# A change to a kernel

A Trainium2 kernel in Tile. Each change is traced through the code before it is run; then its result is given, and at the end why.

## The inputs

From the reference program:

~~~python
D_MODEL = 1024
BATCH = 1
SEQ = 2048
DEPTH = 1
CHUNK = 64
Q_BLOCK = 128
MEM_LEN = 256
EPS = 1e-6
MLA_HEADS = 4
MLA_Q_RANK = 256
MLA_KV_RANK = 128
MLA_NOPE = 64
MLA_ROPE = 32
MLA_V = 128
ROPE_THETA = 10000.0
FOX_HEADS = 4
FOX_DIM = 64
CHK_HEADS = 4
CHK_DIM = 64
CHK_LEFT = 8
BAND = (CHK_LEFT + 1) * CHUNK
REL_MAX = 128
REL_SIZE = (CHUNK - 1) + REL_MAX + 1
A_WIDTH = MLA_HEADS * MLA_V
B_WIDTH = FOX_HEADS * FOX_DIM
C_WIDTH = CHK_HEADS * CHK_DIM
MIX_WIDTH = A_WIDTH + B_WIDTH + C_WIDTH
IN_SIZES = (MLA_Q_RANK, MLA_KV_RANK, MLA_ROPE,
            B_WIDTH, B_WIDTH, B_WIDTH, FOX_HEADS,
            C_WIDTH, C_WIDTH, C_WIDTH)
IN_WIDTH = sum(IN_SIZES)
IN_SPLIT_POINTS = tuple(int(v) for v in np.cumsum(IN_SIZES)[:-1])
CROSS_HEADS = 4
CROSS_DIM = 128
CROSS_WIDTH = CROSS_HEADS * CROSS_DIM
FFN_HIDDEN = ((-(-(8 * D_MODEL) // 3) + 255) // 256) * 256
kernel_name = 'hybrid_mla_fox_chunkrel_block'
_drawn_inputs = setup_inputs
def setup_inputs(seed: int = 0) -> dict:
    key = jax.random.key(seed)
    ks = jax.random.split(key, 24)
    def nrm(k, shape, fan_in):
        return jax.random.normal(k, shape, jnp.float32) * (fan_in ** -0.5)
    def gain(k, shape):
        return 1.0 + 0.05 * jax.random.normal(k, shape, jnp.float32)
    L = DEPTH
    return {
        'x': jax.random.normal(ks[0], (BATCH, SEQ, D_MODEL), jnp.float32),
        'mem': jax.random.normal(ks[1], (BATCH, MEM_LEN, D_MODEL), jnp.float32),
        'norm_mix': gain(ks[2], (L, D_MODEL)),
        'w_in': nrm(ks[3], (L, D_MODEL, IN_WIDTH), D_MODEL),
        'q_norm': gain(ks[4], (L, MLA_Q_RANK)),
        'w_uq': nrm(ks[5], (L, MLA_Q_RANK, MLA_HEADS * (MLA_NOPE + MLA_ROPE)), MLA_Q_RANK),
        'kv_norm': gain(ks[6], (L, MLA_KV_RANK)),
        'w_ukv': nrm(ks[7], (L, MLA_KV_RANK, MLA_HEADS * (MLA_NOPE + MLA_V)), MLA_KV_RANK),
        'f_bias': jax.random.uniform(ks[8], (L, FOX_HEADS), jnp.float32, minval=1.0, maxval=4.0),
        'rel_bias': 0.3 * jax.random.normal(ks[9], (L, CHK_HEADS, REL_SIZE), jnp.float32),
        'out_norm': gain(ks[10], (L, MIX_WIDTH)),
        'w_o': nrm(ks[11], (L, MIX_WIDTH, D_MODEL), MIX_WIDTH),
        'norm_cross': gain(ks[12], (L, D_MODEL)),
        'norm_mem': gain(ks[13], (L, D_MODEL)),
        'w_cq': nrm(ks[14], (L, D_MODEL, CROSS_WIDTH), D_MODEL),
        'w_ckv': nrm(ks[15], (L, D_MODEL, 2 * CROSS_WIDTH), D_MODEL),
        'w_co': nrm(ks[16], (L, CROSS_WIDTH, D_MODEL), CROSS_WIDTH),
        'norm_ffn': gain(ks[17], (L, D_MODEL)),
        'w_gu': nrm(ks[18], (L, D_MODEL, 2 * FFN_HIDDEN), D_MODEL),
        'w_down': nrm(ks[19], (L, FFN_HIDDEN, D_MODEL), FFN_HIDDEN),
        'final_norm': gain(ks[20], (D_MODEL,)),
    }
def setup_inputs(seed=0):
    import zlib
    import numpy as np
    out = dict(_drawn_inputs(seed))
    spreads = {}
    factors = {'norm_cross': 8.0, 'norm_mem': 8.0, 'norm_ffn': 8.0}
    for name, (base, spread) in spreads.items():
        noise = np.random.default_rng([zlib.crc32(name.encode()), seed]).standard_normal(out[name].shape)
        drawn = base * np.exp(spread * noise) if base else spread * noise
        out[name] = jnp.asarray(drawn.astype(out[name].dtype))
    for name, factor in factors.items():
        out[name] = (out[name] * factor).astype(out[name].dtype)
    return out
~~~

## The kernel

This version passes the check below. Parts that the changes do not touch are left out, as marked.

~~~python
from contextlib import ExitStack
import concourse.bass as bass
import concourse.tile as tile
from concourse import mybir
from concourse.masks import make_identity
from concourse._compat import with_exitstack
F32 = mybir.dt.float32
F32R = mybir.dt.float32r
BF16 = mybir.dt.bfloat16
AF = mybir.ActivationFunctionType
ALU = mybir.AluOpType
PSUM = bass.MemoryType.PSUM
P = 128
S = 2048
D = 1024
KT = D // P
MEM = 256
EPS = 1e-6
NCH = 4
CH = 512
# ... lines 21 to 27 left out
def kernel_body(ctx: ExitStack, tc: tile.TileContext, a: dict, out: bass.AP, dbg=None):
    nc = tc.nc
    dbg = dbg or {}
    def f32(ap):
        return ap.bitcast(F32)
    def pool(es, name, **k):
        return es.enter_context(tc.tile_pool(name=name, bufs=1, reuse_waits="tile", **k))
# ... lines 35 to 38 left out
    s_mqn = [[scratch([2, P, CH], f"s_mqn{m}_{c}") for c in range(NCH)] for m in range(2)]
    s_mqr = [scratch([2, P, CH], f"s_mqr{c}") for c in range(NCH)]
    s_mk = [[scratch([2, P, CH], f"s_mk{m}_{c}") for c in range(NCH)] for m in range(2)]
    s_kpe = [scratch([2, 32, CH], f"s_kpe{c}") for c in range(NCH)]
    s_mv = [scratch([2, CH, 512], f"s_mv{c}") for c in range(NCH)]
    s_qk = [[scratch([2, P, CH], f"s_qk{m}_{c}") for c in range(NCH)] for m in range(8)]
    s_fcv = [scratch([CH, 8, P], f"s_fcv{c}") for c in range(NCH)]
    s_cum = scratch([2, 2, 4, 16, P], "s_cum")
    s_ck = scratch([2, P, 4, MEM], "s_ck")
    s_cv = scratch([2, P, 2, 512], "s_cv")
    s_y = [scratch([CH, D], f"s_y{c}") for c in range(NCH)]
    s_x2 = [scratch([CH, D], f"s_x2_{c}") for c in range(NCH)]
    s_x3 = [scratch([CH, D], f"s_x3_{c}") for c in range(NCH)]
    s_h2 = [scratch([CH, D], f"s_h2_{c}") for c in range(NCH)]
    s_h3 = [scratch([CH, D], f"s_h3_{c}") for c in range(NCH)]
    s_g = [[scratch([P, HALF], f"s_g{i}_{f}") for f in range(NF)] for i in range(2)]
    nc.scalar.preload_act_table_set("natural_log_exp_and_others")
    const = pool(ctx, "const")
    sp = pool(ctx, "small")
    ident = const.tile([P, P], F32, name="ident")
    make_identity(nc, ident)
    ident2 = const.tile([P, 64], F32, name="ident2")
    nc.vector.tensor_add(ident2, ident[:, 0:64], ident[:, 64:128])
    mask_d = const.tile([P, CH], F32, name="mask_d")
    nc.gpsimd.memset(mask_d, 0.0)
    nc.gpsimd.affine_select(out=mask_d[:, CH - P:CH], in_=mask_d[:, CH - P:CH], pattern=[[-1, P]],
                            compare_op=ALU.is_ge, fill=BIG, base=0, channel_multiplier=1)
    gains = const.tile([P, 48], F32, name="gains")
# ... lines 67 to 85 stand in the diff
            seq += [(lh, rh), (lh, rl), (ll, rh)]
        n = len(seq)
        for i, (l, r) in enumerate(seq):
# ... lines 89 to 110 stand in the diff
            nc.vector.tensor_scalar(out=dst[:, lo:hi], in0=src[:, lo:hi], scalar1=rs[:, i:i + 1],
                                    scalar2=nt[:, i:i + 1], op0=ALU.mult, op1=ALU.mult)
    def transpose_split(hts, goff, hpool, ppool, tag, bufs, ptag="tp", pbufs=2):
        steps, r = transpose_steps(hts, goff, hpool, ppool, tag, bufs, ptag, pbufs)
        for f in steps:
            f()
        return r
    def transpose_steps(hts, goff, hpool, ppool, tag, bufs, ptag="tp", pbufs=2):
        hs, ls = [], []
        n = len(hts) * P
        def one(kt):
            ps = ppool.tile([P, CH], F32, name="tr_ps", tag=ptag, bufs=pbufs)
            for t, ht in enumerate(hts):
                nc.tensor.transpose(ps[:, t * P:(t + 1) * P], ht[:, kt * P:(kt + 1) * P], ident)
            g = gains[:, goff + kt:goff + kt + 1]
            th = hpool.tile([P, n], F32R, name="trh", tag=tag + "h", bufs=bufs)
            tl = hpool.tile([P, n], F32R, name="trl", tag=tag + "l", bufs=bufs)
            nc.scalar.mul(th, ps[:, 0:n], g)
            nc.vector.scalar_tensor_tensor(out=tl, in0=ps[:, 0:n], scalar=g, in1=f32(th),
                                           op0=ALU.mult, op1=ALU.subtract)
            hs.append(th)
            ls.append(tl)
        return [lambda kt=kt: one(kt) for kt in range(KT)], (hs, ls)
    def split(raw, hi, lo):
        nc.vector.tensor_copy(hi, raw)
        nc.gpsimd.tensor_sub(lo, raw, f32(hi))
    def split_ps(ps, hi, lo):
        nc.scalar.copy(hi, ps)
        nc.vector.tensor_sub(lo, ps, f32(hi))
    with ExitStack() as es:
        xp = pool(es, "p1x")
        op = pool(es, "p1o")
        hp = pool(es, "p1h")
        wp = pool(es, "p1w")
# ... lines 145 to 189 stand in the diff
        def store2(dst, sh, sl, rows=P):
            nc.sync.dma_start(dst[0], f32(sh[0:rows, :]))
            nc.sync.dma_start(dst[1], f32(sl[0:rows, :]))
        def block0(c, hT, w):
            hh, hl = hT
# ... lines 195 to 212 stand in the diff
            sink = cst[:, c * 4:c * 4 + 4, 1, :]
            kp = op.tile([P, 4, 32], F32, name="kp", tag="kp", bufs=2)
            tab = op.tile([P, 2, CH], F32, name="tab", tag="tab", bufs=1)
            nc.sync.dma_start(tab, a["ropeT"][:, :, c * CH:(c + 1) * CH].rearrange("i p n -> p i n"))
            cT = []
            def rope_k():
                t1 = op.tile([P, 4, 16], F32, name="t1", tag="t1", bufs=2)
                t2 = op.tile([P, 4, 16], F32, name="t2", tag="t2", bufs=2)
                x1, x2 = kr[:, :, 0:16], kr[:, :, 16:32]
# ... lines 222 to 229 left out
            def turn_c(j):
                ps = pp.tile([P, CH], F32, name="cTp", tag="tp", bufs=2)
                for t in range(4):
                    nc.tensor.transpose(ps[:, t * P:(t + 1) * P], cn[t][:, j * P:(j + 1) * P], ident)
                g = gains[:, G_Q + j:G_Q + j + 1]
                th = op.tile([P, CH], F32R, name="cTh", tag=f"cTh{j}", bufs=1)
                tl = op.tile([P, CH], F32R, name="cTl", tag=f"cTl{j}", bufs=1)
                nc.scalar.mul(th, ps, g)
                nc.vector.scalar_tensor_tensor(out=tl, in0=ps, scalar=g, in1=f32(th), op0=ALU.mult, op1=ALU.subtract)
                cT.append((th, tl))
            def turn_k():
                ps = pp.tile([P, CH], F32, name="kpT", tag="tp", bufs=2)
                for t in range(4):
                    nc.tensor.transpose(ps[0:32, t * P:(t + 1) * P], kp[:, t, :], ident)
                sh, sl = stage("kpT")
                split_ps(ps[0:32, :], sh[0:32, :], sl[0:32, :])
                store2(s_kpe[c], sh, sl, 32)
            def queries(m):
                ps = pp.tile([P, CH], F32, name="m2", tag="m2", bufs=3)
                mm3(ps, [((uqh[:, k, m, :], uql[:, k, m, :]), cT[k]) for k in range(2)])
                sh, sl = stage("st")
                split_ps(ps, sh, sl)
                store2(s_mqn[m][c], sh, sl)
            rr = []
            def rope_q():
                for m in range(2):
                    ps = pp.tile([P, CH], F32, name="m2", tag="m2", bufs=3)
                    mm3(ps, [((uqh[:, k, 2 + m, :], uql[:, k, 2 + m, :]), cT[k]) for k in range(2)])
                    r = op.tile([P, CH], F32, name="r", tag=f"r{m}", bufs=1)
                    nc.vector.tensor_mul(r, ps, tab[:, m, :])
                    rr.append(r)
                nc.vector.tensor_add(rr[0], rr[0], rr[1])
            def rope_q2():
                sh, sl = stage("st")
                nc.scalar.copy(sh, rr[0])
                nc.gpsimd.tensor_sub(sl, rr[0], f32(sh))
                store2(s_mqr[c], sh, sl)
            def keys(m):
                ps = pp.tile([P, CH], F32, name="m2", tag="m2", bufs=3)
                mm3(ps, [((ukh[:, m * P:(m + 1) * P], ukl[:, m * P:(m + 1) * P]), cT[2])])
                sh, sl = stage("st")
                split_ps(ps, sh, sl)
                store2(s_mk[m][c], sh, sl)
            def vals(t):
                ts = slice(t * P, (t + 1) * P)
                ps = pp.tile([P, CH], F32, name="m2", tag="m2", bufs=3)
                mm3(ps, [((cT[2][0][:, ts], cT[2][1][:, ts]), (ukh[:, 256:768], ukl[:, 256:768]))])
                sh, sl = stage("st")
                split_ps(ps, sh, sl)
                store2([s_mv[c][i, t * P:(t + 1) * P, :] for i in range(2)], sh, sl)
            return ([rope_k] + [lambda j=j: turn_c(j) for j in range(3)] + [turn_k]
                    + [rope_q, lambda: queries(0), lambda: queries(1), rope_q2]
                    + [lambda m=m: keys(m) for m in range(2)]
                    + [lambda t=t: vals(t) for t in range(4)])
        def block1(c, hT, w, t):
            hh, hl = hT
            ts = slice(t * P, (t + 1) * P)
            ps = pp.tile([P, CH], F32, name="mm", tag="mm", bufs=3)
# ... lines 288 to 295 stand in the diff
            def tile_(m):
                ms = slice(m * P, (m + 1) * P)
# ... lines 298 to 309 stand in the diff
            fp = op
            fb = fp.tile([P, 4], F32, name="fb")
            nc.scalar.dma_start(fb, a["f_bias"].partition_broadcast(P).rearrange("p o f -> p (o f)"))
            wa = fp.tile([P, 420], F32, name="fwa", tag="ck", bufs=2)
            wb = fp.tile([P, 420], F32, name="fwb", tag="ck", bufs=2)
            z, e, u, v = (wa[:, 64 * i:64 * i + 64].rearrange("p (t h) -> p t h", h=4) for i in range(4))
            nc.vector.tensor_add(z, lf, fb.unsqueeze(1).broadcast_to([P, 16, 4]))
            nc.vector.tensor_scalar(out=u, in0=z, scalar1=-1.0, scalar2=None, op0=ALU.mult)
            nc.vector.tensor_tensor(out=v, in0=z, in1=u, op=ALU.min)
            nc.scalar.activation(e, v, AF.Exp)
            nc.vector.tensor_scalar(out=u, in0=e, scalar1=1.0, scalar2=None, op0=ALU.add)
            nc.vector.tensor_scalar(out=v, in0=u, scalar1=-1.0, scalar2=None, op0=ALU.add)
            nc.vector.tensor_sub(v, e, v)
            nc.scalar.activation(e, u, AF.Ln)
            nc.vector.reciprocal(u, u)
            nc.vector.tensor_mul(v, v, u)
# ... lines 326 to 333 stand in the diff
            zf = z.rearrange("p t h -> p (t h)")
            p1 = pp.tile([P, CH], F32, name="fg1", tag="m2", bufs=3)
            nc.tensor.matmul(p1[:, 0:64], tri, zf, start=True, stop=True)
            p2 = pp.tile([P, CH], F32, name="fg2", tag="m2", bufs=3)
            nc.tensor.matmul(p2[:, 0:64], ones, zf, start=True, stop=True)
            nc.vector.tensor_copy(e, p2[:, 0:64].rearrange("p (t h) -> p t h", h=4))
            nc.vector.memset(u[:, 0, :], 0.0)
            for t in range(1, 16):
                nc.vector.tensor_add(u[:, t, :], u[:, t - 1, :], e[:, t - 1, :])
# ... lines 343 to 346 left out
            p3 = pp.tile([P, CH], F32, name="fg3", tag="m2", bufs=3)
            nc.tensor.transpose(p3[0:64, 0:P], v.rearrange("p t h -> p (t h)"), ident)
            ch, cl = wa[0:64, 256:384], wb[0:64, 256:384]
            split_ps(p3[0:64, 0:P], ch.bitcast(F32R), cl.bitcast(F32R))
            for m in range(2):
                for i, x in enumerate((ch, cl)):
                    if m:
                        nc.vector.tensor_scalar(out=x, in0=x, scalar1=-1.0, scalar2=None, op0=ALU.mult)
                    nc.sync.dma_start(s_cum[m, i].rearrange("h t p -> (h t) p"), x)
        def merge(main, side):
            n = len(main)
            for i, f in enumerate(main):
# ... lines 359 to 381 stand in the diff
            merge(b1[4:8] + block23(2, c0, hT[c0], w2), side)
# ... lines 383 to 403 stand in the diff
            ts = slice(t * P, (t + 1) * P)
# ... lines 405 to 411 stand in the diff
        scp = pool(es, "asc")
        ptp = pool(es, "ap")
        bp = pool(es, "ab")
        pp = pool(es, "app", space=PSUM)
        class Unit:
            pass
        def qt(name, tag, bufs):
            p = bp if tag[0] == "c" or tag == "vb" else qp
            return p.tile([P, CH], F32R, name=name, tag=tag, bufs=bufs)
        KV = {}
        def prep(kind, h, g):
            u = Unit()
            u.kind, u.h, u.g = kind, h, g
            if kind == "M":
# ... lines 426 to 428 left out
                hs = slice((h % 2) * 64, (h % 2) * 64 + 64)
                for i, (q, k, v) in enumerate(((u.qa, ka, va), (u.qb, kb, vb))):
                    nc.sync.dma_start(f32(q[0:64, :]), s_mqn[h // 2][g][i, hs, :])
                    nc.sync.dma_start(f32(q[64:96, :]), s_mqr[g][i, h * 32:(h + 1) * 32, :])
                    nc.sync.dma_start(f32(k[0:64, :]), s_mk[h // 2][g][i, hs, :])
# ... lines 434 to 436 left out
                nc.sync.dma_start(f32(u.qa[96:100, :]), s_mask[0:4, :])
                nc.sync.dma_start(f32(ka[96:100, :]), s_mask[4:8, :])
# ... lines 439 to 441 left out
            hs = slice((h % 2) * 64, (h % 2) * 64 + 64)
            qs = [s_qk[m0 + h // 2][g][i, hs, :] for i in range(2)]
            ks = [s_qk[m0 + 2 + h // 2][g][i, hs, :] for i in range(2)]
# ... lines 445 to 469 left out
        BT = {}
        def bias_tab(h):
# ... lines 472 to 474 left out
            nc.scalar.mul(bt, bt, -1.0)
# ... lines 476 to 478 left out
        def scores(u):
            kind, h, g = u.kind, u.h, u.g
            u.p = []
            u.l = sp.tile([P, 4], F32, name="l", tag="l", bufs=4)
            u.w0 = []
            steps = []
            late = []
            def plan(t):
                i = 4 * g + t
                qs = slice(t * P, (t + 1) * P)
# ... lines 489 to 492 left out
                def piece(done, n, first):
                    if first:
# ... lines 495 to 498 left out
                        u.p.append(v.pt)
                        u.w0.append(k0)
                        v.m = sp.tile([P, 4], F32, name="m", tag="m", bufs=8)
                    ps = pp.tile([P, CH], F32, name="s", tag="s", bufs=3)
                    b = 0
                    while b < n:
# ... lines 505 to 507 left out
                        ks = slice(o * P, (o + run) * P)
# ... lines 509 to 516 left out
                        for j, (l, r) in enumerate(seq):
# ... lines 518 to 522 left out
                    if kind == "M":
                        nc.vector.tensor_scalar(out=dst, in0=ps[:, 0:w], scalar1=-MLA_SCALE, scalar2=v.prev,
                                                op0=ALU.mult, op1=ALU.min, accum_out=mo)
                    elif kind == "F" and done + n < nk:
                        nc.vector.tensor_scalar(out=dst, in0=ps[:, 0:w], scalar1=1.0, scalar2=v.prev,
                                                op0=ALU.mult, op1=ALU.min, accum_out=mo)
                    else:
                        b0 = (k0 - (i - 4) + done) * P
                        add = mask_d[:, CH - w:CH] if kind == "F" else BT[h][:, b0:b0 + w]
                        nc.vector.tensor_tensor_reduce(out=dst, in0=ps[:, 0:w], in1=add, scale=1.0,
                                                       scalar=3.0e38 if v.prev is None else v.prev, op0=ALU.add,
                                                       op1=ALU.min, accum_out=mo)
                    v.prev = mo
                def exp():
                    nc.scalar.activation(v.pt[:, 0:nk * P], v.pt[:, 0:nk * P], AF.Exp, bias=v.prev, scale=-1.0,
                                         accum_out=u.l[:, t:t + 1])
                done = 0
                while done < nk:
                    n = min(4 - (k0 + done) % 4, nk - done)
                    cost = (3 if kind == "M" else 2) * max(n, 2) / 4
                    steps.append((cost, lambda done=done, n=n: piece(done, n, done == 0)))
                    done += n
                    if len(steps) > 1 and late:
                        steps.append((0, late.pop()))
                late.append(exp)
            for t in range(4):
                plan(t)
            steps.append((0, late.pop()))
            return steps
        cnt = [0]
        def values(u):
# ... lines 554 to 559 left out
            st = Unit()
# ... lines 561 to 564 left out
            def tr(b):
                t0, t1 = cover(b)
                ps = pp.tile([P, CH], F32, name="tp", tag="tp", bufs=4)
                for t in range(t0, t1):
                    o = (b - u.w0[t]) * P
                    nc.tensor.transpose(ps[:, t * P:(t + 1) * P], u.p[t][:, o:o + P], ident)
                hi = ptp.tile([P, CH], F32R, name="pth", tag="pth", bufs=6)
                lo = ptp.tile([P, CH], F32R, name="ptl", tag="ptl", bufs=6)
# ... lines 573 to 583 left out
            def pv(b):
                hi, lo, cs = pts.pop(b)
                kv = KV[kind, h, b // 4]
                vs = slice((b % 4) * P, (b % 4 + 1) * P)
                if b == blocks[0]:
                    st.ps = pp.tile([P, CH], F32, name="pv", tag="pv", bufs=1)
# ... lines 590 to 596 left out
            def fin():
# ... lines 598 to 601 left out
                ps = pp.tile([P, CH], F32, name="tp", tag="tp", bufs=4)
# ... lines 603 to 612 left out
                c0 = h * P if kind == "M" else (512 if kind == "F" else 768) + h * 64
# ... lines 614 to 638 left out
        held = [o for o in order if o[0] == "C"][-2:]
# ... lines 640 to 645 left out
        for _, s in scores(units[0]):
# ... lines 647 to 668 left out
    with ExitStack() as es:
        xp = pool(es, "ox")
        wp = pool(es, "ow")
        hp = pool(es, "oh")
        rp = pool(es, "or")
        pp = pool(es, "opp", space=PSUM)
        def loadw(src, tag, bufs, k):
            n = src.shape[1]
            th = wp.tile([P, n], F32R, name="wh_", tag=tag + "h", bufs=bufs)
            tl = wp.tile([P, n], F32R, name="wl_", tag=tag + "l", bufs=bufs)
# ... lines 679 to 683 left out
        def load_wq(k):
            th, tl = wqp.tile([P, 512], F32R, name=f"wqh{k}"), wqp.tile([P, 512], F32R, name=f"wql{k}")
# ... lines 686 to 689 left out
        def load_y(c):
            hts = []
            for t in range(2):
                yt = xp.tile([P, D], F32, name="yt", tag="yt", bufs=3)
                nc.sync.dma_start(yt, s_y[c // 2][(c % 2) * 256 + t * P:(c % 2) * 256 + (t + 1) * P, :])
                ht = xp.tile([P, D], F32, name="yht", tag="ht", bufs=4)
# ... lines 696 to 702 left out
        for c in range(8):
            hh, hl = yT.pop(c)
# ... lines 705 to 712 left out
            for t in range(2):
                ts = slice(t * P, (t + 1) * P)
                r0 = c * 256 + t * P
# ... lines 716 to 720 left out
                    ps = pp.tile([P, CH], F32, name="mm", tag="mm", bufs=6)
# ... lines 722 to 724 left out
                ht = rp.tile([P, D], F32, name="xh", tag="xh", bufs=2)
                rms_rows(xt, [(0, D)], ht, sp)
                nc.scalar.dma_start(s_h2[c // 2][rr, :], ht)
    with ExitStack() as es:
        xp = pool(es, "cx")
        hp = pool(es, "ch")
        ap_ = pool(es, "ca")
        rp = pool(es, "cr")
        wp = pool(es, "cw")
        pp = pool(es, "cpp", space=PSUM)
        def load_x2(c):
            hts = []
            for t in range(4):
                ht = xp.tile([P, D], F32, name="ht", tag="ht", bufs=4)
# ... lines 739 to 743 left out
        def cq(h, xT):
            hs = slice(h * P, (h + 1) * P)
# ... lines 746 to 751 left out
        def soft(h, q):
# ... lines 753 to 756 left out
            for t in range(4):
                ts = slice(t * P, (t + 1) * P)
# ... lines 759 to 763 left out
                nc.scalar.activation(pt[:, t, :], pt[:, t, :], AF.Exp, bias=m[:, t:t + 1], scale=-1.0,
                                     accum_out=l[:, t:t + 1])
# ... lines 766 to 769 left out
        def val(h, pt):
            hs = slice(h * P, (h + 1) * P)
# ... lines 772 to 786 left out
        def outp(c, oT, t):
            ts = slice(t * P, (t + 1) * P)
# ... lines 789 to 796 left out
            ht = rp.tile([P, D], F32, name="xh", tag="xh", bufs=2)
            rs, nt = rms_scale(xt, [(0, D)], ht, sp)
# ... lines 799 to 801 left out
        xT = turn(load_x2(0))
# ... lines 803 to 805 left out
        for k in range(4):
            r = rp.tile([P, D], F32, name="wraw", tag="x3", bufs=3)
            nc.sync.dma_start(r, a["w_co"][0][k * P:(k + 1) * P, :])
            wc.append((wp.tile([P, D], F32R, name=f"wch{k}"), wp.tile([P, D], F32R, name=f"wcl{k}")))
# ... lines 810 to 812 left out
        for c in range(NCH):
            if c + 1 < NCH:
                hts = load_x2(c + 1)
# ... lines 816 to 826 left out
            if c + 1 < NCH:
                xT = turn(hts)
# ... lines 829 to 834 left out
    with ExitStack() as es:
        xp = pool(es, "fx")
        hp = pool(es, "fh")
        wp = pool(es, "fw", side="right")
        gp = pool(es, "fg")
        hp2 = pool(es, "fh2")
        pp = pool(es, "fpp", space=PSUM)
        w_gu = a["w_gu"][0].rearrange("(k p) n -> p k n", p=P)
        def load_h(c):
            hts = []
            for t in range(4):
                ht = xp.tile([P, D], F32, name="ht", tag="ht", bufs=8)
# ... lines 847 to 851 left out
            return tuple(hb.tile([P, CH], F32R, name=f"b{n}_{j}{x}", tag=f"b{n}_{j}{x}", bufs=1) for x in "hl")
# ... lines 853 to 857 left out
        def blocks(h1, h2):
            B = {}
            lo, hi = slice(0, 512), slice(512, 1024)
# ... lines 861 to 870 left out
                    ps = pp.tile([P, CH], F32, name="tp", tag="tp", bufs=2)
# ... lines 872 to 887 left out
        def prep_w(f):
            r = []
            for o in (0, FF):
                x = wp.tile([P, 2, CH], F32, name="graw", tag="graw", bufs=3)
                nc.sync.dma_start(x.rearrange("p i (k n) -> p (i k) n", n=P), w_gu[:, :, o + f * P:o + (f + 1) * P])
                r.append(x)
            a11, a12, a21, a22 = r[0][:, 0, :], r[0][:, 1, :], r[1][:, 0, :], r[1][:, 1, :]
            def ws(name):
                return wp.tile([P, CH], F32, name=name, tag=name, bufs=1)
# ... lines 897 to 902 left out
            for i, x in enumerate((a11, s1, a12, s2, s3, s4, a22)):
                t = tuple(wp.tile([P, CH], F32R, name="aw" + y, tag="aw" + y, bufs=5) for y in "hl")
                split2(x, t, i % 3)
                res.append(t)
            return res
        def block(ps, w, b):
            mm3(ps, [((w[0][:, j * P:(j + 1) * P], w[1][:, j * P:(j + 1) * P]), b[j]) for j in range(4)])
        def gated(half, f, B, after):
            a11, s1, a12, s2, s3, s4, a22 = prep_w(f)
            def acc(name):
                return pp.tile([P, CH], F32, name=name, tag="g", bufs=6)
# ... lines 914 to 917 left out
            nc.scalar.copy(p1, ps)
# ... lines 919 to 922 left out
            nc.scalar.copy(z5, ps)
# ... lines 924 to 955 left out
        for st in stages.values():
            st()
# ... lines 958 to 966 left out
    with ExitStack() as es:
        rp = pool(es, "dr")
        wp = pool(es, "dw")
        gp = pool(es, "dg")
        xp = pool(es, "dx")
        pp = pool(es, "dpp", space=PSUM)
        GRP = 2
        fgain = xp.tile([P, D], F32, name="fgain")
        acc = [xp.tile([P, D], F32, name=f"acc{t}") for t in range(16)]
        def load_f(f):
            g = rp.tile([P, S], F32, name="graw", tag="graw", bufs=2)
            for i in range(2):
                nc.sync.dma_start(g[:, i * HALF:(i + 1) * HALF], s_g[i][f])
            w = rp.tile([P, D], F32, name="draw", tag="draw", bufs=2)
            nc.sync.dma_start(w, a["w_down"][0][f * P:(f + 1) * P, :])
            return g, w
        def split_w(w, eng):
            wh = wp.tile([P, D], F32R, name="wdh", tag="wdh", bufs=4)
            wl = wp.tile([P, D], F32R, name="wdl", tag="wdl", bufs=4)
            nc.vector.tensor_copy(wh, w)
            eng.tensor_sub(wl, w, f32(wh))
            return wh, wl
        def split_c(g, c, eng):
            cs = slice(c * CH, (c + 1) * CH)
            gh = gp.tile([P, CH], F32R, name="gh", tag="gh", bufs=14)
            gl = gp.tile([P, CH], F32R, name="gl", tag="gl", bufs=14)
            nc.scalar.copy(gh, g[:, cs])
            eng.tensor_sub(gl, g[:, cs], f32(gh))
            return gh, gl
        for f0 in range(0, NF, GRP):
            raw = [load_f(f) for f in range(f0, f0 + GRP)]
            engs = (nc.vector, nc.gpsimd) if f0 == 0 else (nc.gpsimd, nc.gpsimd)
            ws = [split_w(w, engs[0]) for _, w in raw]
            gs = [[] for _ in raw]
            for c in range(NCH):
                for i, (g, _) in enumerate(raw):
                    gs[i].append(split_c(g, c, engs[i % 2]))
# ... lines 1004 to 1008 left out
            for t in range(16):
                ts = slice((t % 4) * P, (t % 4 + 1) * P)
                last = f0 + GRP == NF
                if last:
                    ss = sp.tile([P, 2], F32, name="ss", tag="ss", bufs=4)
                    junk = xp.tile([P, 512], BF16, name="junk", tag="junk", bufs=2)
                for n in range(2):
                    ns = slice(n * 512, (n + 1) * 512)
                    ps = pp.tile([P, CH], F32, name="dn", tag="dn", bufs=6)
                    mm3(ps, [((g[t // 4][0][:, ts], g[t // 4][1][:, ts]), (w[0][:, ns], w[1][:, ns])) for g, w in ops])
                    nc.vector.tensor_add(acc[t][:, ns], ps, acc[t][:, ns])
                    if last:
                        nc.scalar.activation(junk, acc[t][:, ns], AF.Square, accum_out=ss[:, n:n + 1])
                if last:
                    v = sp.tile([P, 1], F32, name="v", tag="v", bufs=4)
                    rs = sp.tile([P, 1], F32, name="rs", tag="rs", bufs=4)
                    nt = sp.tile([P, 1], F32, name="nt", tag="nt", bufs=4)
                    nc.vector.tensor_add(v, ss[:, 0:1], ss[:, 1:2])
                    nc.scalar.activation(rs, v, AF.Sqrt, bias=epsc, scale=1.0 / D)
                    nc.vector.tensor_scalar(out=v, in0=v, scalar1=-0.5 / D, scalar2=-0.5 * EPS, op0=ALU.mult,
                                            op1=ALU.add)
                    nc.vector.reciprocal(rs, rs)
                    nc.vector.tensor_scalar(out=nt, in0=rs, scalar1=rs, scalar2=v, op0=ALU.mult, op1=ALU.mult)
                    nc.vector.tensor_scalar(out=rs, in0=nt, scalar1=1.5, scalar2=rs, op0=ALU.add, op1=ALU.mult)
                    ot = xp.tile([P, D], F32, name="ot", tag="ot", bufs=3)
                    for n in range(2):
                        ns = slice(n * 512, (n + 1) * 512)
                        if n == 0 and t < 15:
                            nc.scalar.mul(ot[:, ns], acc[t][:, ns], rs)
                            nc.gpsimd.tensor_mul(ot[:, ns], ot[:, ns], fgain[:, ns])
                        else:
                            nc.vector.scalar_tensor_tensor(out=ot[:, ns], in0=acc[t][:, ns], scalar=rs,
                                                           in1=fgain[:, ns], op0=ALU.mult, op1=ALU.mult)
                        nc.sync.dma_start(out[t * P:(t + 1) * P, ns], ot[:, ns])
_INS = ["x", "mem", "f_bias", "w_o", "w_cq", "w_ckv", "w_co", "norm_ffn", "w_gu", "w_down", "final_norm"]
def _arrays(inputs):
    import numpy as np
    arrays = {n: np.ascontiguousarray(inputs[n]) for n in _INS}
# ... lines 1047 to 1055 stand in the diff
    w = np.asarray(inputs["w_uq"])[0].reshape(256, 4, 96)
    arrays["w_uq"] = np.ascontiguousarray(np.concatenate(
        [w[:, :, 0:64].reshape(256, 256), w[:, :, 64:96].reshape(256, P),
         np.concatenate([w[:, :, 80:96], w[:, :, 64:80]], axis=2).reshape(256, P)], axis=1))
    w = np.asarray(inputs["w_ukv"])[0].reshape(P, 4, 192)
    arrays["w_ukv"] = np.ascontiguousarray(np.concatenate(
        [w[:, :, 0:64].reshape(P, 256), w[:, :, 64:192].reshape(P, 512)], axis=1))
    mask = np.zeros((8, CH), np.float32)
    for r in range(4):
        mask[r, r * P:r * P + 64] = 1.0
        mask[4 + r, r * P + 64:r * P + 128] = -BIG
    arrays["mask_rows"] = mask
    pos = np.arange(S, dtype=np.float32)
    inv = np.float32(10000.0) ** (-np.arange(0, 32, 2, dtype=np.float32) / np.float32(32))
    ang = pos[:, None] * inv[None, :]
    cos, sin = np.cos(ang), np.sin(ang)
    arrays["ropeT"] = np.ascontiguousarray(np.stack(
        [np.tile(np.concatenate([cos.T, cos.T]), (4, 1)), np.tile(np.concatenate([-sin.T, sin.T]), (4, 1))]
    ).astype(np.float32))
    ck = np.stack([cos, sin], axis=1).astype(np.float32).reshape(16, P, 2, 16)
    arrays["ropeK"] = np.ascontiguousarray(ck.transpose(1, 0, 2, 3))
    return arrays
def kernel(**inputs):
    import numpy as np
# ... lines 1080 to 1082 left out
    arrays = _arrays(inputs)
    aps = {n: nc.dram_tensor(f"in_{n}_dram", v.shape, mybir.dt.from_np(v.dtype), kind="ExternalInput").ap()
           for n, v in arrays.items()}
    o = nc.dram_tensor("out_0_dram", (1, S, D), F32, kind="ExternalOutput").ap()
    with tile.TileContext(nc) as tc:
        kernel_body(tc, aps, o[0])
    r = _run(nc, [{f"in_{n}_dram": v for n, v in arrays.items()}], core_ids=[0])
    return r.results[0]["out_0_dram"]
~~~

## The check

Each version is built for the chip and then run in the instruction-level simulator with its race detector on. The run must end, and the outputs must be finite and agree with the reference within bounds. A version can fail by a data race, a semaphore race, a deadlock, NaN or inf, wrong values, a read of memory that it has not written, or a refusal by the build. The simulator fills memory that was never written with NaN and refuses most reads of bytes that still belong to an earlier tile. Tile gives a tile its slot at its first write; tiles of one tag take their slots in the order in which the code first writes them, while other ready work may be reordered; a deadlock over slots is found when the kernel is built. The race detector takes semaphore waits and drains, with what follows from them, as order. Queue order serves between TensorE's matmuls and transposes, except in the row-tile case below; on another engine it does not order a compute instruction's write after an earlier compute instruction's read, whatever the distance. It also counts as data races, when nothing orders them, two engines on one PSUM bank and 32-partition quadrant, reads included; two matmuls from different row tiles of one tiling mode into one bank and quadrant; and two Pool instructions in which different Q7 cores both read or both write the same 16 partitions, the cores being counted from each operand's start partition. A wait on an engine's compute instruction covers its earlier compute instructions. Most reads of SBUF or PSUM bytes last written under another tensor's name are refused, padding included.

## Change 1, to the kernel above

~~~diff
--- before.py
+++ after.py
@@ -67,19 +67,7 @@
     G_MIX, G_OUT, G_CROSS, G_MEM, G_Q, G_KV = 0, 8, 16, 24, 32, 34
     lf = const.tile([P, 16, 4], F32, name="lf")
     s_mask = scratch([8, CH], "s_mask")
-    with ExitStack() as es:
-        g0 = pool(es, "g0", side="right")
-        g0p = pool(es, "g0p", space=PSUM)
-        graw = g0.tile([35, P], F32, name="graw")
-        nc.scalar.dma_start(graw, a["gains"])
-        mrow = g0.tile([8, CH], F32, name="mrow")
-        nc.scalar.dma_start(mrow, a["mask_rows"])
-        mrnd = g0.tile([8, CH], F32R, name="mrnd")
-        nc.gpsimd.tensor_copy(mrnd, mrow)
-        nc.scalar.dma_start(s_mask, f32(mrnd))
-        gps = g0p.tile([P, 48], F32, name="gps")
-        nc.tensor.transpose(gps[:, 0:35], graw, ident[0:35, 0:35])
-        nc.vector.tensor_copy(gains[:, 0:35], gps[:, 0:35])
+    nc.scalar.dma_start(gains[:, 0:35], a["gains"])
     def mm3(ps, pairs, start=True, stop=True):
         seq = []
         for (lh, ll), (rh, rl) in pairs:
@@ -89,22 +77,25 @@
             nc.tensor.matmul(ps, l, r, start=start and i == 0, stop=stop and i == n - 1)
     epsc = const.tile([P, 1], F32, name="epsc")
     nc.vector.memset(epsc, EPS)
-    def rms_scale(src, segs, junk, small):
-        n = len(segs)
-        ss = small.tile([P, 4], F32, name="rms_ss", tag="rms_ss", bufs=4)
-        rs = small.tile([P, 4], F32, name="rms_rs", tag="rms_rs", bufs=4)
-        nt = small.tile([P, 4], F32, name="rms_nt", tag="rms_nt", bufs=4)
-        for i, (lo, hi) in enumerate(segs):
-            nc.scalar.activation(junk[:, lo:hi], src[:, lo:hi], AF.Square, accum_out=ss[:, i:i + 1])
-        for i, (lo, hi) in enumerate(segs):
-            nc.scalar.activation(rs[:, i:i + 1], ss[:, i:i + 1], AF.Ln, bias=epsc, scale=1.0 / (hi - lo))
-            nc.vector.tensor_scalar(out=nt[:, i:i + 1], in0=ss[:, i:i + 1], scalar1=-0.5 / (hi - lo),
-                                    scalar2=-0.5 * EPS, op0=ALU.mult, op1=ALU.add)
+    def rms_newton(ss, sizes):
+        n = len(sizes)
+        rs = sp.tile([P, 4], F32, name="rms_rs", tag="rms_rs", bufs=4)
+        nt = sp.tile([P, 4], F32, name="rms_nt", tag="rms_nt", bufs=4)
+        runs = [(0, n)] if len(set(sizes)) == 1 else [(i, i + 1) for i in range(n)]
+        for i, j in runs:
+            nc.scalar.activation(rs[:, i:j], ss[:, i:j], AF.Ln, bias=epsc, scale=1.0 / sizes[i])
+            nc.vector.tensor_scalar(out=nt[:, i:j], in0=ss[:, i:j], scalar1=-0.5 / sizes[i], scalar2=-0.5 * EPS,
+                                    op0=ALU.mult, op1=ALU.add)
         nc.scalar.activation(rs[:, 0:n], rs[:, 0:n], AF.Exp, scale=-0.5)
         nc.vector.tensor_mul(nt[:, 0:n], nt[:, 0:n], rs[:, 0:n])
         nc.vector.tensor_mul(nt[:, 0:n], nt[:, 0:n], rs[:, 0:n])
         nc.vector.tensor_scalar(out=nt[:, 0:n], in0=nt[:, 0:n], scalar1=1.5, scalar2=None, op0=ALU.add)
         return rs, nt
+    def rms_scale(src, segs, junk, small):
+        ss = small.tile([P, 4], F32, name="rms_ss", tag="rms_ss", bufs=4)
+        for i, (lo, hi) in enumerate(segs):
+            nc.scalar.activation(junk[:, lo:hi], src[:, lo:hi], AF.Square, accum_out=ss[:, i:i + 1])
+        return rms_newton(ss, [hi - lo for lo, hi in segs])
     def rms_rows(src, segs, dst, small, junk=None):
         rs, nt = rms_scale(src, segs, dst if junk is None else junk, small)
         for i, (lo, hi) in enumerate(segs):
@@ -145,45 +136,74 @@
         stp = pool(es, "p1st")
         pp = pool(es, "p1p", space=PSUM)
         BLK = [420, 512, 512, 512]
+        def load_wk(b, k):
+            wh = wp.tile([P, 512], F32R, name=f"wh{b}", tag="wh", bufs=11)
+            wl = wp.tile([P, 512], F32R, name=f"wl{b}", tag="wl", bufs=11)
+            wr = wp.tile([P, 512], F32, name=f"wr{b}", tag="wr", bufs=4)
+            o = BLK[b] if b < 4 else 512
+            c0 = sum(BLK[:b]) if b < 4 else (b - 4) * 512
+            src = a["w_in"] if b < 4 else a["w_ckv"][0]
+            nc.sync.dma_start(wr[:, 0:o], src[k * P:(k + 1) * P, c0:c0 + o])
+            nc.vector.tensor_copy(wh[:, 0:o], wr[:, 0:o])
+            eng = nc.gpsimd if k % 2 else nc.vector
+            eng.tensor_sub(wl[:, 0:o], wr[:, 0:o], f32(wh[:, 0:o]))
+            return wh, wl
         def load_block(b):
-            w = []
-            for k in range(KT):
-                wh = wp.tile([P, 512], F32R, name=f"wh{b}", tag="wh", bufs=11)
-                wl = wp.tile([P, 512], F32R, name=f"wl{b}", tag="wl", bufs=11)
-                wr = wp.tile([P, 512], F32, name=f"wr{b}", tag="wr", bufs=4)
-                o = BLK[b] if b < 4 else 512
-                c0 = sum(BLK[:b]) if b < 4 else (b - 4) * 512
-                src = a["w_in"] if b < 4 else a["w_ckv"][0]
-                nc.sync.dma_start(wr[:, 0:o], src[k * P:(k + 1) * P, c0:c0 + o])
-                nc.vector.tensor_copy(wh[:, 0:o], wr[:, 0:o])
-                eng = nc.gpsimd if k % 2 else nc.vector
-                eng.tensor_sub(wl[:, 0:o], wr[:, 0:o], f32(wh[:, 0:o]))
-                w.append((wh, wl))
-            return w
-        def load_x(c, src=None, n=4):
-            hts = []
+            return [load_wk(b, k) for k in range(KT)]
+        def load_x(c, src=None, n=CH, goff=G_MIX):
+            hs, ls = [], []
+            def one(k):
+                r = xp.tile([P, CH], F32, name="xr", tag="xr", bufs=4)
+                nc.sync.dma_start(r[:, 0:n], (a["xT"] if src is None else src)[k * P:(k + 1) * P, c * CH:c * CH + n])
+                th = hp.tile([P, n], F32R, name="hTh", tag="hTh", bufs=16)
+                tl = hp.tile([P, n], F32R, name="hTl", tag="hTl", bufs=16)
+                g = gains[:, goff + k:goff + k + 1]
+                nc.scalar.mul(th, r[:, 0:n], g)
+                nc.vector.scalar_tensor_tensor(out=tl, in0=r[:, 0:n], scalar=g, in1=f32(th), op0=ALU.mult,
+                                               op1=ALU.subtract)
+                hs.append(th)
+                ls.append(tl)
+            return [lambda k=k: one(k) for k in range(KT)], (hs, ls)
+        rcol = op.tile([P, 18], F32, name="rcol")
+        ones = op.tile([P, P], F32, name="ones")
+        nc.gpsimd.memset(ones, 1.0)
+        def stats(c, src=None, n=4):
+            ss = sp.tile([P, 4], F32, name="ss", tag="rms_ss", bufs=4)
             for t in range(n):
-                r0 = c * CH + t * P
-                ht = xp.tile([P, D], F32, name="ht", tag="ht", bufs=5)
+                ht = xp.tile([P, D], F32, name="ht", tag="ht", bufs=2)
+                r0 = c * CH + t * P if src is None else t * P
                 nc.sync.dma_start(ht, (a["x"][0] if src is None else src)[r0:r0 + P, :])
-                rms_rows(ht, [(0, D)], ht, sp, xp.tile([P, D], BF16, name="junk", tag="junk", bufs=1))
-                hts.append(ht)
-            return hts
-        def turn_x(hts, goff=G_MIX):
-            return transpose_steps(hts, goff, hp, pp, "hT", 16, pbufs=2)
+                nc.scalar.activation(ht, ht, AF.Square, accum_out=ss[:, t:t + 1])
+            rs, nt = rms_newton(ss, [D] * n)
+            nc.vector.tensor_mul(rcol[:, c * 4:c * 4 + n], rs[:, 0:n], nt[:, 0:n])
+        def spread_rows(c, n=4):
+            ps = pp.tile([P, CH], F32, name="rb", tag="tp", bufs=2)
+            for t in range(n):
+                dg = op.tile([P, P], F32, name="dg", tag="dg", bufs=2)
+                nc.gpsimd.tensor_scalar(out=dg, in0=ident, scalar1=rcol[:, c * 4 + t:c * 4 + t + 1], scalar2=None,
+                                        op0=ALU.mult)
+                nc.tensor.matmul(ps[:, t * P:(t + 1) * P], ones, dg, start=True, stop=True)
+            rb = op.tile([P, CH], F32, name="rb", tag="rb", bufs=2)
+            nc.scalar.copy(rb[:, 0:n * P], ps[:, 0:n * P])
+            return rb
         def mla_weights():
-            r1 = xp.tile([P, 2, 4, P], F32, name="r1", tag="ht", bufs=5)
+            r1 = xp.tile([P, 2, 4, P], F32, name="r1", tag="ht", bufs=2)
             nc.sync.dma_start(r1, a["w_uq"].rearrange("(k p) (m n) -> p k m n", p=P, n=P))
             uqh = op.tile([P, 2, 4, P], F32R, name="uqh")
             uql = op.tile([P, 2, 4, P], F32R, name="uql")
             split(r1, uqh, uql)
-            r2 = xp.tile([P, 768], F32, name="r2", tag="ht", bufs=5)
+            r2 = xp.tile([P, 768], F32, name="r2", tag="ht", bufs=2)
             nc.sync.dma_start(r2, a["w_ukv"])
             ukh = op.tile([P, 768], F32R, name="ukh")
             ukl = op.tile([P, 768], F32R, name="ukl")
             split(r2, ukh, ukl)
             return uqh, uql, ukh, ukl
         cst = op.tile([P, 16, 2, 16], F32, name="cst")
+        def round_masks():
+            mr = xp.tile([8, 2, CH], F32, name="mr", tag="ht", bufs=2)
+            nc.sync.dma_start(mr[:, 0, :], a["mask_rows"])
+            nc.vector.tensor_copy(mr[:, 1, :].bitcast(F32R), mr[:, 0, :])
+            nc.sync.dma_start(s_mask, mr[:, 1, :])
         def stage(name, w=CH):
             return (stp.tile([P, w], F32R, name=name + "h", tag="sth", bufs=3),
                     stp.tile([P, w], F32R, name=name + "l", tag="stl", bufs=3))
@@ -195,18 +215,30 @@
             n = 420
             kr = op.tile([P, 4, 32], F32, name="kr", tag="kr", bufs=2)
             cn = []
+            def pair(k, t):
+                ts = slice(t * P, (t + 1) * P)
+                return (hh[k][:, ts], hl[k][:, ts]), (w[k][0][:, 0:n], w[k][1][:, 0:n])
             def tile_(t):
-                ts = slice(t * P, (t + 1) * P)
                 ps = pp.tile([P, CH], F32, name="mm", tag="mm", bufs=3)
-                mm3(ps[:, 0:n], [((hh[k][:, ts], hl[k][:, ts]), (w[k][0][:, 0:n], w[k][1][:, 0:n])) for k in range(KT)])
+                mm3(ps[:, 0:n], [pair(k, t) for k in range(KT)])
+                finish(t, ps)
+            def first():
+                ps = [pp.tile([P, CH], F32, name="mm", tag="mm", bufs=3) for _ in range(3)]
+                ps.append(pp.tile([P, CH], F32, name="m2", tag="m2", bufs=3))
+                for k in range(KT):
+                    for t in range(4):
+                        mm3(ps[t][:, 0:n], [pair(k, t)], start=k == 0, stop=k == KT - 1)
+                for t in range(4):
+                    finish(t, ps[t])
+            def finish(t, ps):
                 ck = op.tile([P, 420], F32, name="ck", tag="ck", bufs=2)
-                nc.scalar.copy(ck, ps[:, 0:n])
+                nc.scalar.mul(ck, ps[:, 0:n], rcol[:, c * 4 + t:c * 4 + t + 1])
                 cq = op.tile([P, 384], F32, name="cq", tag="cq", bufs=4)
                 rms_rows(ck, [(0, 256), (256, 384)], cq, sp)
                 nc.gpsimd.tensor_copy(kr[:, t, :], ck[:, 384:416])
                 nc.gpsimd.tensor_copy(lf[:, c * 4 + t, :], ck[:, 416:420])
                 cn.append(cq)
-            return [lambda t=t: tile_(t) for t in range(4)], (kr, cn)
+            return ([lambda t=t: tile_(t) for t in range(4)] if c else [first]), (kr, cn)
         def mla(c, kr, cn, mw):
             uqh, uql, ukh, ukl = mw
             cosk = cst[:, c * 4:c * 4 + 4, 0, :]
@@ -288,8 +320,10 @@
             mm3(ps, [((hh[k][:, ts], hl[k][:, ts]), w[k]) for k in range(KT)])
             sv = stp.tile([P, 8, P], F32R, name="sv", tag="sv", bufs=1)
             psv = ps.rearrange("p (h n) -> p h n", n=64)
-            nc.scalar.copy(sv[:, :, 0:64], psv)
-            nc.vector.tensor_sub(sv[:, :, 64:128], psv, f32(sv[:, :, 0:64]))
+            rc = rcol[:, c * 4 + t:c * 4 + t + 1]
+            nc.scalar.mul(sv[:, :, 0:64], psv, rc)
+            nc.vector.scalar_tensor_tensor(out=sv[:, :, 64:128], in0=psv, scalar=rc, in1=f32(sv[:, :, 0:64]),
+                                           op0=ALU.mult, op1=ALU.subtract)
             nc.sync.dma_start(s_fcv[c][t * P:(t + 1) * P, :, :], f32(sv))
         def block23(b, c, hT, w):
             hh, hl = hT
@@ -298,12 +332,11 @@
                 ps = pp.tile([P, CH], F32, name="mm", tag="mm", bufs=3)
                 mm3(ps, [((w[k][0][:, ms], w[k][1][:, ms]), (hh[k], hl[k])) for k in range(KT)])
                 sh, sl = stage("st")
-                if m < 2:
-                    nc.scalar.mul(sh, ps, -0.125)
-                    nc.vector.scalar_tensor_tensor(out=sl, in0=ps, scalar=-0.125, in1=f32(sh),
-                                                   op0=ALU.mult, op1=ALU.subtract)
-                else:
-                    split_ps(ps, sh, sl)
+                r = op.tile([P, CH], F32, name="r", tag=f"r{m % 2}", bufs=1)
+                nc.vector.scalar_tensor_tensor(out=r, in0=ps, scalar=-0.125 if m < 2 else 1.0, in1=rb[c], op0=ALU.mult,
+                                               op1=ALU.mult)
+                nc.scalar.copy(sh, r)
+                nc.gpsimd.tensor_sub(sl, r, f32(sh))
                 store2(s_qk[(b - 2) * 4 + m][c], sh, sl)
             return [lambda m=m: tile_(m) for m in range(4)]
         def forget():
@@ -326,8 +359,7 @@
             nc.vector.tensor_add(e, e, v)
             nc.vector.tensor_scalar(out=z, in0=z, scalar1=0.0, scalar2=None, op0=ALU.min)
             nc.vector.tensor_sub(z, z, e)
-            tri, ones = wb[:, 0:P], wb[:, P:2 * P]
-            nc.gpsimd.memset(ones, 1.0)
+            tri = wb[:, 0:P]
             nc.gpsimd.memset(tri, 1.0)
             nc.gpsimd.affine_select(out=tri, in_=tri, pattern=[[1, P]], compare_op=ALU.is_ge, fill=0.0,
                                     base=0, channel_multiplier=-1)
@@ -359,23 +391,31 @@
                 f()
                 for g in side[len(side) * i // n:len(side) * (i + 1) // n]:
                     g()
-        st, h0 = turn_x(load_x(0))
+        rb = {}
+        st, h0 = load_x(0)
         hT = {0: h0}
-        merge(st, [])
-        w0 = load_block(0)
+        w0 = []
+        for k in range(KT):
+            st[k]()
+            w0.append(load_wk(0, k))
+        stats(0)
         mw = mla_weights()
+        round_masks()
         nc.scalar.dma_start(cst, a["ropeK"])
         for half in range(2):
             c0, c1 = 2 * half, 2 * half + 1
-            st, hT[c1] = turn_x(load_x(c1))
+            st, hT[c1] = load_x(c1)
             b0, r = block0(c0, hT[c0], w0)
             merge(b0, st)
+            stats(c1)
             w1 = load_block(1)
             side = mla(c0, *r, mw)
             b0, r = block0(c1, hT[c1], w0)
             b1 = [lambda c=c, t=t: block1(c, hT[c], w1, t) for c in (c0, c1) for t in range(4)]
             merge(b0 + b1[0:4], side)
             w2 = load_block(2)
+            for c in (c0, c1):
+                rb[c] = spread_rows(c)
             side = mla(c1, *r, mw)
             if half == 1:
                 side.append(forget)
@@ -383,21 +423,26 @@
             merge(block23(2, c1, hT[c1], w2), [])
             w3 = load_block(3)
             merge(block23(3, c0, hT[c0], w3), [])
-            st = []
             if half == 0:
-                st, hT[2] = turn_x(load_x(2))
+                st, hT[2] = load_x(2)
+                stats(2)
                 w0 = load_block(0)
             else:
-                st, hm = turn_x(load_x(0, a["mem"][0], 2), G_MEM)
+                st, hm = load_x(0, a["memT"], MEM, G_MEM)
+                stats(4, a["mem"][0], 2)
                 w4 = load_block(4)
             merge(block23(3, c1, hT[c1], w3), st)
         hh, hl = hm
+        rm = spread_rows(4, 2)
         for h in range(4):
             ps = pp.tile([P, CH], F32, name="mm", tag="mm", bufs=3)
             mm3(ps[:, 0:MEM], [((w4[k][0][:, h * P:(h + 1) * P], w4[k][1][:, h * P:(h + 1) * P]), (hh[k], hl[k]))
                                for k in range(KT)])
             sh, sl = stage("mk", MEM)
-            split_ps(ps[:, 0:MEM], sh, sl)
+            r = op.tile([P, CH], F32, name="r", tag=f"r{h % 2}", bufs=1)
+            nc.vector.tensor_mul(r[:, 0:MEM], ps[:, 0:MEM], rm[:, 0:MEM])
+            nc.scalar.copy(sh, r[:, 0:MEM])
+            nc.gpsimd.tensor_sub(sl, r[:, 0:MEM], f32(sh))
             store2([s_ck[i, :, h, :] for i in range(2)], sh, sl)
         w5 = load_block(5)
         for t in range(2):
@@ -405,7 +450,9 @@
             ps = pp.tile([P, CH], F32, name="m2", tag="m2", bufs=3)
             mm3(ps, [((hh[k][:, ts], hl[k][:, ts]), w5[k]) for k in range(KT)])
             sh, sl = stage("mv")
-            split_ps(ps, sh, sl)
+            rc = rcol[:, 16 + t:17 + t]
+            nc.scalar.mul(sh, ps, rc)
+            nc.vector.scalar_tensor_tensor(out=sl, in0=ps, scalar=rc, in1=f32(sh), op0=ALU.mult, op1=ALU.subtract)
             store2([s_cv[i, :, t, :] for i in range(2)], sh, sl)
     with ExitStack() as es:
         qp = pool(es, "aq")
@@ -1047,9 +1094,11 @@
     u = np.arange(768)
     idx = np.clip(639 - u, -63, 128) + 63
     arrays["rel_ext"] = np.ascontiguousarray(np.tile(np.asarray(inputs["rel_bias"])[0][:, idx], (1, P)))
-    arrays["gains"] = np.concatenate([np.asarray(inputs[n])[0].reshape(-1, P) for n in
-                                      ("norm_mix", "out_norm", "norm_cross", "norm_mem", "q_norm",
-                                       "kv_norm")])
+    arrays["gains"] = np.ascontiguousarray(np.concatenate(
+        [np.asarray(inputs[n])[0].reshape(-1, P) for n in ("norm_mix", "out_norm", "norm_cross", "norm_mem", "q_norm",
+                                                           "kv_norm")]).T)
+    arrays["xT"] = np.ascontiguousarray(np.asarray(inputs["x"])[0].T)
+    arrays["memT"] = np.ascontiguousarray(np.asarray(inputs["mem"])[0].T)
     w = np.asarray(inputs["w_in"])[0]
     arrays["w_in"] = np.ascontiguousarray(np.concatenate(
         [w[:, i:j] for i, j in ((0, 416), (1184, 1188), (928, 1184), (1700, 1956), (416, 928), (1188, 1700))], axis=1))
~~~

### Trace

1. The diff in order.
 - The g0/g0p pools, the PE transpose of the gains and the mask rounding go; one DMA fills `gains[:, 0:35]`.
 - `rms_scale` is divided into squares plus `rms_newton` (tags `rms_ss`, `rms_rs`, `rms_nt`).
 - `load_wk` is one k of `load_block`.
 - `load_x` reads `xT`/`memT` through `xr` (4 slots) into `hTh`/`hTl` (16 each).
 - `stats`, `rcol`, `ones`, `spread_rows` (`dg`, `rb`, PSUM tag `tp`) and `round_masks` are new; `ht` goes from 5 to 2 slots.
 - `block0` gains `first` (three `mm` banks, one `m2`) and scales by `rcol`; `block1` scales by `rcol`.
 - `block23` writes `r`, tag `r{m % 2}`, bufs 1, in pool `op`.
 - `forget` uses the outer `ones`; the driver and memory part are rewired; the host adds `xT`, `memT` and a transposed `gains`.

2. Gains. Rows per vector: 8+8+8+8+2+1 = 35. The host array is [35,128] transposed, so [128,35], equal to `gains[:, 0:35]`. Column `G_KV` = 34 is the last one. The removed transpose gave the same layout. Shapes and writer agree.

3. Mask rows. Who writes `s_mask` before `prep` reads it? `round_masks` loads `mr[:, 0, :]`, VectorE rounds it into `mr[:, 1, :]`, and sync stores that. `mr` is [8,2,512], 4096 bytes, the size of an `ht` slot. Both halves are written before they are read, and Tile tracks the dependency from the DRAM store to the later load. Closed.

4. Space in phase 1. `xp`: before, 5·4096 + 2048 = 22528 bytes; now 4·2048 + 2·4096 = 16384, so −6144. `op`: `rcol` 72 (96 padded), `ones` 512, `dg` 1024, `rb` 4096, so +5728. Net −416. The tags `r0` and `r1` already existed. PSUM: tp 2 + mm 3 + m2 3 = 8 banks. It fits.

5. `hT` slots. hT[0] takes 8 of the 16 slots and hT[1] the other 8. hT[2] is loaded beside `block23(3, c1, ...)` and takes the slots of hT[0], last read by `block23(3, c0, ...)`, which is written earlier. hT[3] takes those of hT[1], and `hm` those of hT[2]. `merge([first], st)` has n = 1, so all 8 loads follow `first`. No cycle here.

6. `first`. Four accumulation groups are open together. Does one `start` clear another's bits? They stand in four tiles, each a separate bank; the Trainium skill's PSUM page limits the clear to the bank and quadrants of the output. k = 0 starts and k = 7 stops. `finish` then reads each tile, and `rcol[:, 0:4]` comes from `stats(0)`, written before `block0`. Closed.

7. `rcol` ranges. `stats(0)` writes 0..3, `stats(1)` 4..7, `stats(2)` 8..11, `stats(3)` 12..15, `stats(4, mem, 2)` 16..17. Each call precedes its reader: `stats(c1)` comes before the second `block0`, and `stats(4)` before `spread_rows(4, 2)`. Width 18 covers them. The norm factor commutes with the projection, since it scales rows of x while the gain scales its columns. Values stand.

8. `spread_rows`. `dg` is ident times a per-partition scalar, so ones.T @ dg puts rcol[col] in every row, which is what `block23` needs with tokens on the free axis. GpSimd reads only SBUF here. The four matmuls each write 128 different columns of one bank and none accumulates, so a clear of bits harms no data. `rb` has 2 slots: rb[0], rb[1], then rb[2], rb[3], then `rm`; every earlier holder's last read is written before the next holder's first write. Closed.

9. Operands in `block23`: `in0=ps` is PSUM and `in1=rb[c]` SBUF, one PSUM tensor input. `gpsimd.tensor_sub(sl, r, f32(sh))` touches SBUF only. Legal.

10. Tag `r0`, bufs 1. `rope_q` also uses it: `r = op.tile([P, CH], F32, name="r", tag=f"r{m}", bufs=1)`, and `rope_q2`, a later step, reads `rr[0]` in `nc.scalar.copy(sh, rr[0])` and in the `tensor_sub`. Can a `block23` tile fall between them? The merge is `merge(b1[4:8] + block23(2, c0, hT[c0], w2), side)`. Main has 8 steps. Side has 1+3+1+4+2+4 = 15: index 5 is `rope_q`, 6 and 7 `queries`, 8 `rope_q2`.
 - i=0: side[0:1]; i=1: [1:3]; i=2: [3:5].
 - i=3 (the last `block1`): [5:7], so `rope_q`, `queries(0)`.
 - i=4: first main[4] = `block23` m=0, then [7:9], so `queries(1)`, `rope_q2`.
 So the m=0 tile of `block23`, tag `r0`, is written in the code between `rope_q` and `rope_q2`.

11. Can the scheduler run `rope_q2` early to free the slot? The new `r` needs the only `r0` slot, held by `rr[0]` until both reads of `rope_q2` end. The first of them writes `sh`, tag `sth`. First writes in `sth` follow code order: `queries(0)`, then `block23` m=0, then `queries(1)`, then `rope_q2`. The `sh` of `block23` m=0 is written by `nc.scalar.copy(sh, r)`, which reads the new `r`. Hence:
 - new `r` waits for `rope_q2`'s reads of `rr[0]`;
 - `rope_q2`'s `sh` waits for its turn behind `block23`'s `sh`;
 - `block23`'s `sh` waits for the new `r`.
 The cycle is closed. Three `sth` slots do not help, since the order is what binds. The old `block23` made `sh` straight from `ps` and held no `r`.

12. Half 1 has `forget` appended, so side has 16 steps, two per main step: `rope_q` (5) after i=2, `rope_q2` (8) after i=4, again behind `block23` m=0. The same cycle. The earlier merge with `mla(c0)` has only `block0` and `block1` steps and is free of it.

13. Other places: the `r0`/`r1` use in the memory part alternates after all `mla` steps, with no later reader of `rr[0]`. `forget`'s `ones` is memset under its own name before use.

14. Weighing. Steps 2 to 9 give no build refusal for space or operands and no wrong value. The cycle of steps 10 and 11 follows from the code order and holds on every schedule, and it is met while slots are given at build, before any simulation. The forecast is a deadlock over the `r0` slot in half 0.

Verdict before the run: it deadlocks (chance of passing: 4 in 100).

### Result

The version deadlocked.

~~~text
DeadlockException: Deadlock detected!
Tile hTh_2033 (needed by I-2035, InstActivation from kernel.py::161) is waiting for a slot of tag 'hTh' (without tag= or offset=, a tile's tag is its name) of pool 'p1h' (bufs=16); all of that tag's slots are held by hTh_237, hTh_249, hTh_261, hTh_273, hTh_285, hTh_297, hTh_309, hTh_321, hTh_553, hTh_559, hTh_565, hTh_571, hTh_577, hTh_583, hTh_589, hTh_595.
Tile xr_2121 (needed by I-2122, InstDMACopy from kernel.py::157) is waiting for a slot of tag 'xr' (without tag= or offset=, a tile's tag is its name) of pool 'p1x' (bufs=4); all of that tag's slots are held by xr_2031, xr_2037, xr_2076, xr_2082.
Tile dg_2991 (needed by I-2992, InstTensorScalarPtr from kernel.py::183) is waiting for a slot of tag 'dg' (without tag= or offset=, a tile's tag is its name) of pool 'p1o' (bufs=2); all of that tag's slots are held by dg_2985, dg_2988.
Tile ht_2414 (needed by I-2415, InstDMACopy from kernel.py::175) is waiting for a slot of tag 'ht' (without tag= or offset=, a tile's tag is its name) of pool 'p1x' (bufs=2); all of that tag's slots are held by ht_2408, ht_2411.
Tile wh3_1766 (needed by I-1770, InstTensorCopy from kernel.py::147) is waiting for a slot of tag 'wh' of pool 'p1w' (bufs=11); all of that tag's slots are held by wh2_1128, wh2_1134, wh2_1140, wh2_1146, wh2_1152, wh2_1158, wh2_1164, wh2_1170, wh3_1748, wh3_1754, wh3_1760.
Tile wr3_1792 (needed by I-1793, InstDMACopy from kernel.py::146) is waiting for a slot of tag 'wr' of pool 'p1w' (bufs=4); all of that tag's slots are held by wr3_1768, wr3_1774, wr3_1780, wr3_1786.
Tile tab_3015 (needed by I-3016, InstDMACopy from kernel.py::248) is waiting for a slot of tag 'tab' (without tag= or offset=, a tile's tag is its name) of pool 'p1o' (bufs=1); all of that tag's slots are held by tab_2478.
Tile r_1432 (needed by I-1433, InstTensorScalarPtr from kernel.py::336) is waiting for a slot of tag 'r0' of pool 'p1o' (bufs=1); all of that tag's slots are held by r_1380.
[cut]
~~~

## Trying a fix

Steps 10 and 11 found this fault. `r_1432`, first written by I-1433 from `block23`, waits for the single slot of tag `r0`, held by `r_1380`, which is `rr[0]` of `rope_q`; step 11's cycle through `sth` keeps it there. The message is cut after this line.

~~~diff
--- before.py
+++ after.py
@@ -333,9 +333,8 @@
                 mm3(ps, [((w[k][0][:, ms], w[k][1][:, ms]), (hh[k], hl[k])) for k in range(KT)])
                 sh, sl = stage("st")
-                r = op.tile([P, CH], F32, name="r", tag=f"r{m % 2}", bufs=1)
-                nc.vector.scalar_tensor_tensor(out=r, in0=ps, scalar=-0.125 if m < 2 else 1.0, in1=rb[c], op0=ALU.mult,
-                                               op1=ALU.mult)
-                nc.scalar.copy(sh, r)
-                nc.gpsimd.tensor_sub(sl, r, f32(sh))
+                nc.vector.scalar_tensor_tensor(out=f32(sl), in0=ps, scalar=-0.125 if m < 2 else 1.0, in1=rb[c],
+                                               op0=ALU.mult, op1=ALU.mult)
+                nc.scalar.copy(sh, f32(sl))
+                nc.gpsimd.tensor_sub(sl, f32(sl), f32(sh))
                 store2(s_qk[(b - 2) * 4 + m][c], sh, sl)
             return [lambda m=m: tile_(m) for m in range(4)]
~~~

`block23` now keeps the scaled product in `f32(sl)`, so it needs no `r0` or `r1` slot, and `rope_q2` can follow its turn in `sth` in both halves. No bytes are added. `stl` is written before `sth` there, but both tags keep one stage order, so no cycle arises. The subtraction in place is elementwise, and only its rounded result is stored. The remaining risk is a second fault hidden by the deadlock, such as a race or a value outside its bound. Chance of passing: 82 in 100.

The patched version passed the check.

The pass confirms that the cycle over `r0` was the fault and that it hid no second one that the check finds; the patched version was not run on a chip. The patch cures it: `block23` takes no slot of `rope_q`'s tags. It gives up some slack in `stl`, whose slot is now held from the scaled product on. The memory part still borrows `r{h % 2}`; nothing reads `rr[0]` after it, so it needs no mending.

## Why change 1 failed

The deciding rule is the check's: Tile gives a tile its slot at its first write, and tiles of one tag are first written in code order. A one-slot tag therefore deadlocks when the old holder's last reader stands, in another tag, behind a tile that the new holder feeds. Before the change `block23` filled `sh` and `sl` straight from `ps` and took no slot of `rope_q`'s tags, so the interleaving was harmless.

On a chip. The build stops while the instructions are being ordered, so no program exists and nothing reaches a chip.

The trace in hindsight. The forecast was right. Step 11 decided it, on the interleaving counted in step 10. The `hTh`, `wh` and `xr` waits in the message do not contradict step 5, since a stalled `block23` likely also stalls what would free those slots. The deadlocked version never ran, but the patched version keeps all the lines of the change outside `block23`'s product, and its pass bears out that phase 1 fits, as step 4 held, and, within the check's bounds, the value arguments of steps 6 to 8.

To carry over. When a change makes a helper borrow a tag from steps that are interleaved with it, list the first writes in merged order, find the holder whose slot the new tile needs (with one slot, the holder just before it), and check whether that holder's last reader must itself wait, through another tag's write order, for a tile the new holder feeds.
